# A change to a kernel

A Trainium2 kernel in Tile for eight cores. Each change is traced through the code before it is run; then its result is given, and at the end why.

## The inputs

From the reference program:

~~~python
D_MODEL = 1024
BATCH = 1
SEQ = 256
DEPTH = 2
GRID_W = 64
CTX_LEN = 256
MIX_WIDTH = 2 * D_MODEL
SSD_WIDTH = D_MODEL
SSD_HEAD_DIM = 64
SSD_HEADS = SSD_WIDTH // SSD_HEAD_DIM
SSD_GROUPS = 2
SSD_HPG = SSD_HEADS // SSD_GROUPS
SSD_STATE = 128
SSD_CHUNK = 128
CONV_K = 3
CONV_CH = SSD_WIDTH + 2 * SSD_GROUPS * SSD_STATE
GLA_HEADS = 4
GLA_V_WIDTH = MIX_WIDTH - SSD_WIDTH
GLA_K_WIDTH = GLA_V_WIDTH // 2
GLA_DK = GLA_K_WIDTH // GLA_HEADS
GLA_DV = GLA_V_WIDTH // GLA_HEADS
GLA_GATE_RANK = 16
GLA_GATE_NORM = 16.0
GLA_CHUNK = 64
D_FF = 4 * D_MODEL
EPS = 1e-6
IN_COLS = (2 * SSD_WIDTH + 2 * SSD_GROUPS * SSD_STATE + 2 * SSD_HEADS
           + 2 * GLA_K_WIDTH + 2 * GLA_V_WIDTH + 2 * GLA_GATE_RANK)
kernel_name = 'hybrid_ssd_gla_prefix_dit_block'
_drawn_inputs = setup_float32
def setup_float32(seed: int = 0) -> dict:
    key = jax.random.key(0)
    ks = jax.random.split(key, 24)
    D = D_MODEL
    f32 = jnp.float32
    def nrm(k, shape, scale):
        return jax.random.normal(k, shape, f32) * scale
    dt0 = jnp.exp(jax.random.uniform(ks[10], (DEPTH, 2, SSD_HEADS), f32)
                  * (math.log(0.1) - math.log(0.001)) + math.log(0.001))
    return {
        'x': nrm(ks[0], (BATCH, SEQ, D), 1.0),
        'c': nrm(ks[1], (BATCH, D), 1.0),
        'ctx': nrm(ks[2], (BATCH, CTX_LEN, D), 1.0),
        'c_ctx': nrm(ks[3], (D,), 1.0),
        'w_ada': nrm(ks[4], (DEPTH, D, 6 * D), 0.5 * D ** -0.5),
        'b_ada': nrm(ks[5], (DEPTH, 6 * D), 0.02),
        'norm1_g': 1.0 + nrm(ks[6], (DEPTH, D), 0.02),
        'w_in': nrm(ks[7], (DEPTH, D, IN_COLS), D ** -0.5),
        'conv_w': nrm(ks[8], (DEPTH, CONV_K, CONV_K, CONV_CH), 1.0 / CONV_K),
        'conv_b': nrm(ks[9], (DEPTH, CONV_CH), 0.02),
        'dt_bias': dt0 + jnp.log(-jnp.expm1(-dt0)),
        'a_log': jnp.log(jax.random.uniform(ks[11], (DEPTH, 2, SSD_HEADS), f32, minval=1.0, maxval=16.0)),
        'd_skip': 1.0 + nrm(ks[12], (DEPTH, 2, SSD_HEADS), 0.02),
        'ssd_norm_g': 1.0 + nrm(ks[13], (DEPTH, SSD_WIDTH), 0.02),
        'gla_w2': nrm(ks[14], (DEPTH, 2, GLA_GATE_RANK, GLA_K_WIDTH), GLA_GATE_RANK ** -0.5),
        'gla_b2': nrm(ks[15], (DEPTH, 2, GLA_K_WIDTH), 0.02),
        'gla_norm_g': 1.0 + nrm(ks[16], (DEPTH, GLA_DV), 0.02),
        'w_out': nrm(ks[17], (DEPTH, MIX_WIDTH, D), MIX_WIDTH ** -0.5),
        'norm2_g': 1.0 + nrm(ks[18], (DEPTH, D), 0.02),
        'w_ff1': nrm(ks[19], (DEPTH, D, D_FF), D ** -0.5),
        'w_ff2': nrm(ks[20], (DEPTH, D_FF, D), D_FF ** -0.5),
        'final_norm_g': 1.0 + nrm(ks[21], (D,), 0.02),
    }
def setup_float32(seed=0):
    import zlib
    import numpy as np
    out = dict(_drawn_inputs(seed))
    spreads = {}
    factors = {'norm1_g': 4.978,
     'conv_b': 26.261,
     'd_skip': 200.0,
     'ssd_norm_g': 52.018,
     'gla_b2': 8.0,
     'gla_norm_g': 26.95,
     'norm2_g': 12.348,
     'final_norm_g': 20.732}
    for name, (base, spread) in spreads.items():
        noise = np.random.default_rng([zlib.crc32(name.encode()), seed]).standard_normal(out[name].shape)
        drawn = base * np.exp(spread * noise) if base else spread * noise
        out[name] = __import__('jax').numpy.asarray(drawn.astype(out[name].dtype))
    for name, factor in factors.items():
        out[name] = (out[name] * factor).astype(out[name].dtype)
    return out
def setup_inputs():
    return {k: jnp.asarray(v).astype(jnp.bfloat16) for k, v in setup_float32(0).items()}
~~~

## The kernel

This version passes the check below. Parts that the changes do not touch are left out, as marked.

~~~python
import numpy as np
import ml_dtypes
from concourse import mybir
import concourse.bass as bass
BF = mybir.dt.bfloat16
F32 = mybir.dt.float32
U8 = mybir.dt.uint8
AF = mybir.ActivationFunctionType
OP = mybir.AluOpType
AX = mybir.AxisListType
G8 = [list(range(8))]
EPS = 1e-6
# ... lines 13 to 28 left out
def _consts():
# ... lines 30 to 44 left out
    cb = np.concatenate([ms.reshape(128, 128), rm, im] + [q.astype(np.float32) for q in sq], axis=1).astype(ml_dtypes.bfloat16)
# ... lines 46 to 48 left out
    same = (ii // 64) == (jj // 64)
# ... lines 50 to 54 left out
        self.eng, self.key, self.strict, self.pin, self.last = eng, key, strict, pin, None
# ... lines 56 to 64 left out
def bc(ap, axis, n):
    a = ap.unsqueeze(axis)
    s = list(a.shape)
    s[axis] = n
    return a.broadcast_to(s)
def kernel(tc, ins, outs):
    nc = tc.nc
    P_ = nc.gpsimd
# ... lines 73 to 75 left out
        tc.add_manual_dep(a.ins, b.ins.name, NOSYNC, reason=why)
    strict = set()
    V, S_, T_ = Eng(nc.vector, "V", strict, after), Eng(nc.scalar, "S", strict, after), Eng(nc.tensor, "T", strict, after)
# ... lines 79 to 86 left out
    ca, cb, mg = _consts()
# ... lines 88 to 90 left out
    with tc.sbuf_pool(name="per", bufs=1) as per, tc.sbuf_pool(name="wk", bufs=2) as wk, \
# ... lines 92 to 94 left out
        cur = {"s": 0}
        OWN = ("raw", "xbc", "qd", "em", "ug", "pay", "rec", "Hb", "Sb")
        def WT(shape, dt, name):
            nb = int(np.prod(shape[1:])) * (4 if dt == F32 else 2)
            if name.startswith(OWN):
                return wk.tile(shape, dt, name=name, tag=name, bufs=1)
            if nb <= 512:
                return wk.tile(shape, dt, name=name, tag=name, bufs=2)
            tag, b = ("k1", 6) if nb <= 1024 else ("k2", 4) if nb <= 2048 else ("k4", 2)
            tag += str(cur["s"])
            return wk.tile(shape, dt, name=name, tag=tag, bufs=b)
        def PS(name, dt=F32, small=False, shape=(128, 512), s=None):
            if "alt" in cur:
                cur["alt"] = s = 1 - cur["alt"]
            tag, b = ("ps0", 4) if small or (cur["s"] if s is None else s) == 0 else ("ps1", 4)
            return pp.tile(list(shape), dt, name=name, tag=tag, bufs=b)
# ... lines 111 to 119 left out
        def hold(i, prev):
            tc.add_manual_dep(i.ins, prev.ins.name, SYNC, reason="paced load")
# ... lines 122 to 160 left out
        P_.dma_start(out=rows1[0:96, :], in_=ins["b_ada"][:, :].rearrange("l (k p) -> (l k) p", p=128))
        P_.dma_start(out=rows1[96:112, :], in_=ins["norm1_g"][:, :].rearrange("l (k p) -> (l k) p", p=128))
        P_.dma_start(out=rows1[112:128, :], in_=ins["norm2_g"][:, :].rearrange("l (k p) -> (l k) p", p=128))
# ... lines 164 to 187 left out
        def load_win(l, names, held=None):
            src = ins["w_in"][l, :, :].rearrange("(k p) n -> p k n", p=128)
            for n in names:
                if n == "dt":
                    for d in range(2):
                        j = paced(Y_.dma_start(out=wdt[l][:, :, d, :], in_=src[:, :, bass.ds(pid * 2 + 2560 + 16 * d, 2)],
                                              allow_slow_non_contiguous=True))
                        if held:
                            hold(j, held)
                    continue
                if n == "ga":
                    j = paced(Y_.dma_start(out=wga[l][:], in_=src[:, :, 5664:5696]))
                else:
                    if n in ("B", "C"):
                        off = (pid // 4) * 128 + SEC[n]
                    elif n in ("q", "k"):
                        off = (pid // 2) * 128 + SEC[n]
                    else:
                        off = pid * 128 + SEC[n]
                    for q in range(l):
                        paced(Y_.dma_start(out=win[l][IDX[n]][:, 4 * q:4 * q + 4, :], in_=src[:, 4 * q:4 * q + 4, bass.ds(off, 128)]))
                    j = paced(Y_.dma_start(out=win[l][IDX[n]][:, 4 * l:8, :], in_=src[:, 4 * l:8, bass.ds(off, 128)]))
                if held:
                    hold(j, held)
        wout = []
        wf1, wf2 = [], []
        def load_wout(l, part=(0, 1), held=None):
            if len(wout) == l:
                wout.append([PT([128, 8, 1024], BF, f"wout{j}") for j in range(2)])
            for j in part:
                for q in range(8):
                    i = paced(Y_.dma_start(out=wout[l][j][:, q, :], in_=ins["w_out"][l, j * 1024 + q * 128:j * 1024 + (q + 1) * 128, :]))
                    if held:
                        hold(i, held)
        def load_f1(l, held=None):
# ... lines 223 to 228 left out
        def load_f2(l, held=None):
# ... lines 230 to 245 left out
        def alltoall(pairs, stream):
            with tc.collective(replica_groups=G8, shared_outs=[d for d, _ in pairs], sems=1, stream=stream) as cc:
                (rs,) = cc.sems
                inc = 0
                for d, sr in pairs:
                    inc += cc.remote_dma_broadcast_einops(d, sr, remote_sem=rs, rearrange="R p S f -> S p R f")
# ... lines 252 to 258 left out
        def alltoall2(dsts, srcs, stream):
            with tc.collective(replica_groups=G8, shared_outs=[d[:] for d in dsts], sems=2, stream=stream) as cc:
                incs = [cc.remote_dma_broadcast_einops(d[:], sr[:], remote_sem=rs, rearrange="R p S f -> S p R f")
# ... lines 262 to 264 left out
        def transp(rows, n, name, dt=F32):
            ps = PS("psT", BF, shape=(128, 128))
# ... lines 267 to 287 left out
        def TA(out, in_, func, **kw):
            kind = KIND[func]
            if tab["kind"] != kind:
                ld = nc.scalar.preload_act_table_set(SETN[kind])
                for f in tab["ops"]:
                    after(ld, f, "act table phase")
                if tab["load"] is not None:
                    after(ld, tab["load"], "act table phase")
                tab.update(kind=kind, load=ld, ops=[])
            i = S_.activation(out=out, in_=in_, func=func, **kw)
            after(i, tab["load"], "act table phase")
            tab["ops"].append(i)
            return i
        wsrc = PT([128, 512], BF, "wsrc")
        V.memset(wsrc[:], 0.0)
        def warm(n):
            ps = PS("warm")
            for _ in range(n):
                T_.matmul(ps[:], wsrc[:, 0:128], wsrc[:], start=True, stop=True, skip_group_check=True)
# ... lines 307 to 310 left out
        V.tensor_scalar(out=cmx[:], in0=csr[:], scalar1=-80.0, scalar2=None, op0=OP.max)
        cex = PT([128, 2], F32, "cex")
        TA(out=cex[:], in_=cmx[:], func=AF.Exp, scale=-1.0)
        cln = PT([128, 2], F32, "cln")
        TA(out=cln[:], in_=cex[:], func=AF.Ln, bias=oned[:])
        csg = PT([128, 2], F32, "csg")
        TA(out=csg[:], in_=cln[:], func=AF.Exp, scale=-1.0)
        V.tensor_tensor(out=cs[:], in0=csr[:], in1=csg[:], op=OP.mult)
        def ada_mm(ps, off, l, part, behind=None):
# ... lines 320 to 329 left out
        V.scalar_tensor_tensor(out=xsq[:], in0=xt[:], scalar=1.0, in1=xt[:], op0=OP.mult, op1=OP.mult, accum_out=xss[:])
        xln = PT([64, 1], F32, "xln")
        TA(out=xln[:], in_=xss[:], func=AF.Ln, scale=1.0 / 1024, bias=epsd[0:64, :])
        xrs = PT([64, 1], F32, "xrs")
        TA(out=xrs[:], in_=xln[:], func=AF.Exp, scale=-0.5)
        anegf = PT([128, 8], F32, "anegf")
        TA(out=anegf[:], in_=pbr[:, 1, :], func=AF.Exp)
# ... lines 337 to 339 left out
        V.tensor_scalar(out=xh[:], in0=xt[:], scalar1=xrs[:], scalar2=None, op0=OP.mult)
# ... lines 341 to 363 left out
        def ada_ex(ps, n, key, mid=None, behind=None):
# ... lines 365 to 375 left out
            def fin(l, part, off, stage=None):
# ... lines 377 to 386 left out
        def mkG(l, which):
            base = 96 + 16 * which + 8 * l
            ch = 1 if which == 0 else 4
            t = PT([128, 8, 2], F32, f"G{l}{which}")
            t1 = PT([128, 8, 2], F32, f"Gt{l}{which}")
            V.tensor_scalar(out=t1[:], in0=mod[l][:, ch, :, :], scalar1=1.0, scalar2=None, op0=OP.add)
            V.tensor_tensor(out=t[:], in0=t1[:], in1=bc(p1[:, base:base + 8], 2, 2), op=OP.mult)
            gsc[l, which] = t
# ... lines 395 to 406 left out
        p2 = transp(rows2, 38, "p2")
# ... lines 408 to 432 left out
        V.tensor_scalar(out=nb2[:], in0=p2[:, 34:38], scalar1=-1.0, scalar2=None, op0=OP.mult)
# ... lines 434 to 436 left out
        def rms_sq(s, eng="S"):
# ... lines 438 to 444 left out
        def rms_rs(sq):
            ps = PS("psn")
            for k in range(8):
                mm(ps, ps[:, 0:32], omean[0], sq[:, k, :], k == 0, k == 7)
            ln = WT([128, 32], F32, "nln")
            TA(out=ln[:], in_=ps[:, 0:32], func=AF.Ln, bias=epsd[:])
            rs = WT([128, 32], F32, "nrs")
            TA(out=rs[:], in_=ln[:], func=AF.Exp, scale=-0.5)
            return rs
        def norm_hg(s, l, which, eng="S"):
            cur["s"] = s
            if eng == "V":
                sq = rms_sq(s, eng)
            hg = WT([128, 8, 32], F32, "nhg")
            V.tensor_tensor(out=hg[:], in0=hres[s][:], in1=bc(gsc[l, which][:, :, 1 - s], 2, 32), op=OP.mult)
            return sq if eng == "V" else rms_sq(s), hg
        def norm_mod(s, l, which, sqhg, warmup=0, split=False):
            cur["s"] = s
            si = 1 - s
            sq, hg = sqhg
            rs = rms_rs(sq)
            warm(warmup)
            sh = mod[l][:, 0 if which == 0 else 3, :, si]
            h2 = WT([128, 8, 32], F32, "nh2")
            V.tensor_tensor(out=h2[:], in0=hg[:], in1=bc(rs[:], 1, 8), op=OP.mult)
            u = WT([128, 8 * 32], BF, "nu")
            V.tensor_tensor(out=u[:].rearrange("p (k t) -> p k t", k=8), in0=h2[:], in1=bc(sh, 2, 32), op=OP.add)
            if split:
                ugs = [WT([128, 4, 256], BF, "fu%d%d" % (s, q)) for q in range(2)]
                allgather2(ugs, [u[:, 128 * q:128 * q + 128] for q in range(2)], "R p (k t) -> S p k (R t)", s, dict(k=4))
                return ugs
            ug = WT([128, 8, 256], BF, "ug%d" % s)
            allgather(ug, u, "R p (k t) -> S p k (R t)", s, dict(k=8))
# ... lines 478 to 480 left out
        def steps(gen, n=100):
            s0 = cur["s"]
            for _ in range(n):
                if next(gen, "end") == "end":
                    break
            cur["s"] = s0
        TAPS = {0: [4, 3, 5], 1: [4, 0, 1, 2, 3, 5, 6, 7, 8]}
        def proj(l, ug, name, ps, off):
            o = ps[:, off:off + 256]
            for k in range(8):
                mm(ps, o, win[l][IDX[name]][:, k, :], kview(ug, k), k == 0, k == 7)
        class Conv:
# ... lines 493 to 497 left out
            def proj(a, n, eng):
                cur["s"] = a.s
                t = IDX[n]
                ps = PS("psraw")
                proj(a.l, a.ug, n, ps, 0)
                f = S_.copy if eng == "S" else V.tensor_copy
                a.first = f(out=a.raw[:, t, :], in_=ps[:, 0:256])
            def conv(a, n):
                cur["s"] = a.s
                t = IDX[n]
                ps = PS("pscv")
# ... lines 509 to 512 left out
                ov = ps[:, 0:256].rearrange("p (r c) -> p r c", r=nr)
                for i, tap in enumerate(taps):
                    dr, dc = tap // 3 - 1, tap % 3 - 1
                    r0, r1 = max(0, -dr), nr - max(0, dr)
                    c0, c1 = max(0, -dc), ncol - max(0, dc)
                    mm(ps, ov[:, r0:r1, c0:c1], diag[a.l][:, t, tap, :],
                       iv[:, r0 + dr:r1 + dr, c0 + dc:c1 + dc], i == 0, i == len(taps) - 1)
                a.cv[n] = ps
            def silu(a, n):
# ... lines 522 to 533 stand in the diff
        def phaseG(l, s, ug, g):
            cur["s"] = s
            psd = PS("psdt")
            for m in range(2):
                for k in range(8):
                    mm(psd, psd[:, m * 4:m * 4 + 4], ug[:, k, m * 128:(m + 1) * 128],
                       wdt[l][:, k, :, :].rearrange("p d h -> p (d h)"), m == 0 and k == 0, m == 1 and k == 7)
            psg = PS("psga")
# ... lines 542 to 547 left out
            V.tensor_tensor(out=dtr[:], in0=psd[:, 0:8].rearrange("p (m d h) -> p d m h", m=2, d=2),
                            in1=bc(pbr[:, 0, 4 * l:4 * l + 4].rearrange("p (d h) -> p d h", d=2), 2, 2), op=OP.add)
            dt = WT([128, 2, 2, 2], F32, "dt")
            TA(out=dt[:], in_=dtr[:], func=AF.Softplus)
            mdt = WT([128, 2, 4, 64], BF, "mdt")
            P_.tensor_tensor(out=mdt[:], in0=bc(msk, 2, 4), in1=bc(dt[:].rearrange("p d m h -> p d (m h)"), 3, 64), op=OP.mult)
            gab = WT([32, 256], BF, "gab")
            S_.copy(out=gab[:], in_=psg[0:32, 0:256])
            psl = PS("psla")
# ... lines 557 to 559 left out
            for d in range(2):
                TA(out=la[:, d, :], in_=psl[:, d * 256:(d + 1) * 256], func=AF.Softplus, scale=-1.0,
                   bias=nb2[:, 2 * l + d:2 * l + d + 1])
            g["dt"] = dt, mdt
            yield
            cur["s"] = s
            bcu = WT([128, 2, 256], F32, "bcu")
            V.tensor_tensor_scan(out=bcu[:, 0, :], data0=rm, data1=la[:, 0, :], initial=0.0, op0=OP.mult, op1=OP.add)
            V.tensor_tensor_scan(out=bcu[:, 1, ::-1], data0=rm, data1=la[:, 1, ::-1], initial=0.0, op0=OP.mult, op1=OP.add)
            g["bcu"] = bcu
        CS = {0: [0, 1, 2, 3], 1: [3, 2, 1, 0]}
        class Mix:
            def __init__(b, l, s, ug, A, G, full, prev=None):
                b.l, b.s, b.ug, b.A, b.G, b.full, b.prev = l, s, ug, A, G, full, prev
                b.nst = 4 if s == 0 else 3
            def k(b):
                cur["s"] = b.s
                psk = PS("psk")
                proj(b.l, b.ug, "k", psk, 0)
                b.psk = psk
            def kcopy(b):
                cur["s"] = b.s
                b.kt = WT([128, 256], BF, "kt")
                S_.copy(out=b.kt[:], in_=b.psk[:, 0:256])
            def q(b):
# ... lines 585 to 592 stand in the diff
                proj(b.l, b.ug, "k", psk, 0)
                proj(b.l, b.ug, "q", psk, 256)
                kqt = WT([128, 2, 256], BF, "kq")
                S_.copy(out=kqt[:].rearrange("p a t -> p (a t)"), in_=psk[:])
                b.kt, b.qt = kqt[:, 0, :], kqt[:, 1, :]
            def v(b, eng="S"):
                cur["s"] = b.s
                psv = PS("psv")
                for m in range(2):
                    for k in range(8):
                        mm(psv, psv[:, m * 128:(m + 1) * 128], b.ug[:, k, m * 128:(m + 1) * 128],
                           win[b.l][IDX["v"]][:, k, :], k == 0, k == 7)
                b.vp = WT([128, 2, 128], BF, "vp")
                (S_.copy if eng == "S" else V.tensor_copy)(out=b.vp[:], in_=psv[:, 0:256].rearrange("p (m n) -> p m n", m=2))
            def cols(b):
                b.cols1()
                b.cols2()
            def cols1(b):
                cur["s"] = b.s
                dt, b.mdt = b.G["dt"]
# ... lines 613 to 615 left out
                V.tensor_tensor(out=adt[:], in0=dt[:], in1=bc(aneg[:, 4 * b.l:4 * b.l + 4].rearrange("p (d h) -> p d h", d=2), 2, 2),
# ... lines 617 to 620 left out
                psc = PS("psc")
# ... lines 622 to 632 left out
                if b.full:
# ... lines 634 to 637 left out
                    for x, e in ((0, V), (1, P_)):
                        e.tensor_tensor(out=b.R[:, x, :, :], in0=bc(im, 1, 8), in1=bc(b.chl[:, x, :], 2, 64), op=OP.mult)
            def cols2(b):
                cur["s"] = b.s
                b.bcu = b.G["bcu"]
                b.bl = WT([128, 2, 4], F32, "bl")
# ... lines 644 to 649 stand in the diff
                                 in1=b.bcu[:].rearrange("p d (c i) -> p (d c) i", i=64), op=OP.subtract)
            def diff(b):
                cur["s"] = b.s
                psD = PS("psD")
                for x in range(2):
                    mm(psD, psD[:], sqf[:, 2, :], b.R[:, x, :, :].rearrange("p a i -> p (a i)"), x == 0, False)
                for x in range(2):
                    mm(psD, psD[:].rearrange("p (a i) -> p a i", a=8), nid[:], bc(b.chl[:, x, :], 2, 64), False, x == 1)
                b.psD = psD
            def exps(b):
                b.exps_a()
                b.exps_m()
            def exps_a(b):
                cur["s"] = b.s
                wst0 = WT([128, 8], F32, "wst0")
                TA(out=wst0[:], in_=b.dif[:], func=AF.Exp)
                b.dec = WT([128, 2, 2, 2, 2], F32, "dec")
                TA(out=b.dec[:].rearrange("p c d m h -> p (c d m h)"), in_=b.cc[:, 16:32], func=AF.Exp)
                b.gdec = WT([128, 2, 4], F32, "gdec")
                TA(out=b.gdec[:], in_=b.bl[:], func=AF.Exp, scale=-1.0 / 16)
                b.wst = WT([128, 8], F32, "wst")
                V.tensor_tensor(out=b.wst[:], in0=wst0[:], in1=b.dt[:].rearrange("p d m h -> p (d m h)"), op=OP.mult)
                b.wb = WT([128, 2, 4, 64], BF, "wb")
                P_.tensor_copy(out=b.wb[:].rearrange("p d a q -> p (d a) q"), in_=bc(b.wst[:], 2, 64))
                if b.full:
                    b.F = WT([128, 8], F32, "Fc")
                    TA(out=b.F[:], in_=b.cc[:, 0:8], func=AF.Exp)
# ... lines 677 to 683 stand in the diff
                    b.D = WT([128, 8, 64], F32, "D")
# ... lines 685 to 696 stand in the diff
                for d in range(2):
                    for m in range(2):
                        T_.transpose(pskt[:, (d * 2 + m) * 128:(d * 2 + m + 1) * 128], b.ke[:, d, m * 128:(m + 1) * 128], ident)
                keT = WT([128, 2, 2, 128], BF, "keT")
                (S_.copy if eng == "S" else V.tensor_copy)(out=keT[:].rearrange("p d m n -> p (d m n)"), in_=pskt[:])
                b.keT = keT
            def gupd(b):
                cur["s"] = b.s
                keT = b.keT
                b.psu = [PS("psu%d" % c2) for c2 in range(2)]
                for c2 in range(2):
                    sl = slice(64 * c2, 64 * c2 + 64)
                    for d in range(2):
# ... lines 710 to 738 stand in the diff
                for d in range(2):
                    for m in range(2):
                        sl = slice(m * 128, (m + 1) * 128)
                        mm(psat, psat[:, (d * 2 + m) * 128:(d * 2 + m + 1) * 128], b.ki[:, d, sl], b.qd[:, d, sl], True, True)
                b.attm = attms[b.s]
                V.copy_predicated(out=b.attm[:], mask=bc(mgl, 2, 2), data=psat[:].rearrange("p (d m i) -> p d m i", d=2, m=2))
            def tok(b, eng="S"):
                cur["s"] = b.s
                act = b.A.act
                psx = PS("psxb", BF)
                for t in range(2):
                    for m in range(2):
                        T_.transpose(psx[:, (2 * t + m) * 128:(2 * t + m + 1) * 128], act[:, t, m * 128:(m + 1) * 128], ident)
                b.xb = WT([128, 2, 2, 128], BF, "xb")
                (S_.copy if eng == "S" else V.tensor_copy)(out=b.xb[:].rearrange("p a m n -> p (a m n)"), in_=psx[:])
# ... lines 754 to 760 stand in the diff
                for c2 in range(2):
                    sl = slice(64 * c2, 64 * c2 + 64)
                    for m in range(2):
                        c = 2 * m + c2
# ... lines 765 to 771 stand in the diff
                b.pss = [PS("psst%d" % c2) for c2 in range(2)]
                for c2 in range(2):
                    sl = slice(64 * c2, 64 * c2 + 64)
                    for d in range(2):
                        for m in range(2):
                            if 2 * m + c2 in CS[d][:b.nst]:
                                mm(b.pss[c2], b.pss[c2][:, (2 * d + m) * 128:(2 * d + m + 1) * 128], b.xb[sl, 1, m, :],
                                   b.xw[sl, d, 2 * m:2 * m + 2, :].rearrange("p h q -> p (h q)"), True, True)
            def rec(b):
                cur["s"] = b.s
                Hc, b.entry, b.fin = {}, {0: {}, 1: {}}, {}
                for d in range(2):
                    Hc[d], b.entry[d][CS[d][0]] = b.prev.fin[d] if b.prev else (None, zst)
                for i in range(b.nst):
                    for d in range(2):
# ... lines 787 to 794 stand in the diff
                            for h in range(2):
# ... lines 796 to 812 stand in the diff
                    for d in range(2):
                        for m in range(2):
                            c = 2 * m + c2
                            mm(b.psyo, yo[sl, d, m, :], CT[:, c * 64:(c + 1) * 64], b.entry[d][c][:], True, True)
                b.tt = WT([128, 2, 2, 128], BF, "yt")
                V.tensor_tensor(out=b.tt[:].rearrange("p d m (h q) -> p (d m h) q", h=2),
                                in0=b.psyo[:].rearrange("p (a q) -> p a q", a=8), in1=bc(b.F[:], 2, 64), op=OP.mult)
            def y0(b):
                cur["s"] = b.s
                xsT = b.A.act[:, 0, :]
                b.psy = [PS("psy%d" % c2) for c2 in range(2)]
                for c2 in range(2):
                    mm(b.psy[c2], b.psy[c2][:, 0:128].rearrange("p (m i) -> p m i", m=2), dskd[b.l][:],
                       xsT.rearrange("p (m c i) -> p m c i", m=2, c=2)[:, :, c2, :], True, False)
                for c2 in range(2):
                    sl = slice(64 * c2, 64 * c2 + 64)
                    for h in range(2):
                        hs = slice(64 * h, 64 * h + 64)
                        for m in range(2):
                            for d in range(2):
                                mm(b.psy[c2], b.psy[c2][hs, m * 64:(m + 1) * 64], b.xb[sl, 0, m, hs], b.M[sl, d, 2 * m + h, :], False, False)
            def y1(b):
                cur["s"] = b.s
                for c2 in range(2):
                    sl = slice(64 * c2, 64 * c2 + 64)
                    for m in range(2):
                        for d in range(2):
                            if b.entry[d][2 * m + c2] is not zst:
                                mm(b.psy[c2], b.psy[c2][:, m * 64:(m + 1) * 64], b.tt[sl, d, m, :], ident[sl, sl], False, False)
                pay = b.A.pay
                for c2 in range(2):
                    zv = pay[:, :, 0, :].rearrange("p (m c e) t -> p m c e t", m=2, c=2)[:, :, c2, :, :]
                    V.tensor_tensor(out=zv, in0=b.psy[c2][:, 0:128].rearrange("p (m e t) -> p m e t", m=2, e=2), in1=zv, op=OP.mult)
            def o(b):
                cur["s"] = b.s
                pay = b.A.pay
                pso = PS("pso")
# ... lines 850 to 854 left out
                inter = [(d, c) for d in range(2) for c in CS[d] if b.gentry[d].get(c) is not None]
                for n_, (d, c) in enumerate(inter):
                    mm(pso, pso[:, c * 64:(c + 1) * 64], b.gentry[d][c][:], b.qd[:, d, c * 64:(c + 1) * 64], False, n_ == len(inter) - 1)
                S_.copy(out=pay[:, :, 1, :], in_=pso[:, 0:256].rearrange("p (r t) -> p r t", r=8))
            def send(b):
                cur["s"] = b.s
                pay = b.A.pay
                b.got = WT([128, 8, 3, 32], BF, "rec%d" % b.s)
                alltoall([(b.got[:].rearrange("p r a t -> p r (a t)"), pay[:].rearrange("p r a t -> p r (a t)"))], b.s)
        def outproj(l, s, rec, eng="S"):
            cur["s"] = s
            si = 1 - s
            ysq = WT([128, 8, 2, 32], BF, "osq")
            if eng == "S":
                S_.activation(out=ysq[:], in_=rec[:, :, 0:2, :], func=AF.Square)
            else:
                V.tensor_tensor(out=ysq[:], in0=rec[:, :, 0:2, :], in1=rec[:, :, 0:2, :], op=OP.mult)
# ... lines 872 to 880 stand in the diff
            psA = PS("psoA")
            def ssd(ct):
                cur["s"] = s
                for g in range(2):
                    for r in range(4 * g, 4 * g + 4):
                        mm(psA, psA[:, (g * 8 + ct) * 32:(g * 8 + ct + 1) * 32], wout[l][0][:, r, ct * 128:(ct + 1) * 128], hg[:, 0, r, :],
# ... lines 887 to 891 left out
            pst = PS("psos")
# ... lines 893 to 898 left out
            TA(out=lns[:], in_=pv, func=AF.Ln, bias=epsd[:])
            rs = WT([128, 6, 32], F32, "ors")
            TA(out=rs[:], in_=lns[:], func=AF.Exp, scale=-0.5)
# ... lines 902 to 908 left out
            def m_hn():
                V.tensor_tensor(out=hn[:].rearrange("p (g s) t -> p g s t", g=4),
                                in0=hg[:, 1, :, :].rearrange("p (g s) t -> p g s t", g=4), in1=bc(rs[:, 2:6, :], 2, 2), op=OP.mult)
            def m_ta():
                V.tensor_tensor(out=ta[:], in0=psA[:].rearrange("p (g k t) -> p g k t", g=2, k=8), in1=bc(rs[:, 0:2, :], 2, 8), op=OP.mult)
            for f in (m_ta, m_hn) if eng == "V" else (m_hn, m_ta):
# ... lines 915 to 917 left out
            gate = bc(mod[l][:, 2, :, si], 2, 32)
# ... lines 919 to 922 left out
            ps = PS("psop")
            for ct in range(8):
                yield
                cur["s"] = s
                for r in range(8):
                    mm(ps, ps[:, ct * 32:(ct + 1) * 32], wout[l][1][:, r, ct * 128:(ct + 1) * 128], hn[:, r, :], r == 0, r == 7)
# ... lines 929 to 931 left out
            V.tensor_tensor(out=tmp[:], in0=ps[:, 0:256].rearrange("p (k t) -> p k t", k=8), in1=gate, op=OP.mult)
            V.tensor_tensor(out=hres[s][:], in0=tb[:], in1=tmp[:], op=OP.add)
        class Ffn:
# ... lines 935 to 941 left out
            def up(f, ct, ks=range(8)):
                cur["s"] = f.s
                if ks[0] == 0:
                    f.pf[ct] = PS("psf1")
                for k in ks:
                    mm(f.pf[ct], f.pf[ct][:, 0:256], wf1[f.l][:, k, ct * 128:(ct + 1) * 128], kview(f.u2, k), k == 0, k == 7)
                if ks[-1] == 7:
                    rl = WT([128, 256], BF, "rl")
                    S_.activation(out=rl[:], in_=f.pf[ct][:, 0:256], func=AF.Relu)
                    f.last = V.tensor_tensor(out=f.hid[:, ct, :], in0=rl[:], in1=f.pf[ct][:, 0:256], op=OP.mult)
            def down(f, c2, ks=range(4)):
                cur["s"] = f.s
                if f.snds is None:
# ... lines 955 to 964 left out
                if ks[-1] == 3:
                    for ci in range(2):
# ... lines 967 to 972 left out
                        else:
                            f.last = V.tensor_scalar(out=o, in0=i_, scalar1=g_, scalar2=None, op0=OP.mult)
# ... lines 975 to 981 left out
            def fin(f):
                cur["s"] = f.s
                ps, w = PS("psrs"), f.w
                for q in range(f.nsp):
                    for r in range(8):
                        mm(ps, ps[:, w * q:w * q + w], ident, f.rcvs[q][:, r, :], r == 0, r == 7)
                V.tensor_tensor(out=hres[f.s][:], in0=ps[:, 0:256].rearrange("p (k t) -> p k t", k=8), in1=hres[f.s][:], op=OP.add)
# ... lines 989 to 1001 left out
        a0, a1 = [Conv(0, s, ug[s]) for s in range(2)]
        b0 = Mix(0, 0, ug[0], a0, G0[0], True)
        b1 = Mix(0, 1, ug[1], a1, G0[1], True, b0)
        strict.update("TY")
        pace["n"] = 3
        load_wout(0)
# ... lines 1008 to 1012 left out
        steps(gG[0], 1)
        steps(gG[1], 1)
        b0.kq()
        steps(gG[0])
        steps(gG[1])
        b0.v()
        b0.cols()
        b1.cols()
        b1.kq()
        b1.v()
        a0.proj("xs", "S")
        b0.diff()
        a0.proj("B", "S")
        b1.diff()
        a0.proj("C", "S")
        b0.exps()
        b1.exps()
        b0.gstates()
        a1.proj("xs", "S")
        b0.gupd()
        b0.gatt()
        b0.grec()
        for n in ("xs", "B", "C"):
            a0.conv(n)
            a0.silu(n)
        a1.proj("B", "S")
        b0.tok()
        b0.cb()
        a0.zr()
        b0.states()
        b0.rec()
        a1.proj("C", "S")
        psa = PS("psada", small=True)
        ada_mm(psa, 0, 0, 1)
        ada0 = ada_ex(psa, 64, "b", behind=b0.pool)
        a1.conv("xs")
        a1.silu("xs")
        a1.conv("B")
# ... lines 1051 to 1084 stand in the diff
        sh = norm_hg(0, 0, 1)
        psa = PS("psada", small=True)
        ada_mm(psa, 0, 1, 0)
        g1 = outproj(0, 1, b1.got)
        steps(g1, 1)
        u2c = norm_mod(0, 0, 1, sh)
        steps(g1, 1)
        ada_mm(psa, 32, 1, 1)
        ada1 = ada_ex(psa, 96, "c", behind=b1.pool)
        steps(g1)
# ... lines 1095 to 1106 left out
        steps(dg, 2)
        fc.down(2)
        steps(dg, 1)
# ... lines 1110 to 1112 left out
        mkG(1, 0)
        ada1(1, 1, 32)
        mkG(1, 1)
        for ct in range(3):
            fl.up(ct)
        fc.fin()
# ... lines 1119 to 1121 left out
        for c2 in range(4):
            fl.down(c2)
            steps(dg, 1 + c2 % 2)
        fl.send()
        steps(dg)
# ... lines 1127 to 1129 left out
        bC = Mix(1, 0, ugc, aC, Gc, False)
        steps(gC, 1)
        bC.k()
        steps(gC, 1)
        bC.kcopy()
        bC.cols1()
        fl.fin()
        sh = norm_hg(1, 1, 0, "V")
        steps(gC)
        bC.cols2()
        bC.v("S")
        ugl = norm_mod(1, 1, 0, sh)
        aC.proj("xs", "V")
        aC.proj("B", "V")
        bC.exps()
        aC.conv("xs")
        aC.conv("B")
# ... lines 1147 to 1197 stand in the diff
        steps(outproj(1, 1, bL.got))
        warm(4)
        f = Ffn(1, 1, norm_mod(1, 1, 1, norm_hg(1, 1, 1), 7, True))
        for h in range(2):
            for ct in range(4):
                f.up(ct, range(4 * h, 4 * h + 4))
# ... lines 1204 to 1210 left out
        warm(6)
        f.fin()
        sq = WT([128, 8, 4, 32], BF, "fsq")
        S_.activation(out=sq[:, :, 0:2, :], in_=bc(hres[1][:], 2, 2), func=AF.Square)
        V.tensor_tensor(out=sq[:, :, 2:4, :], in0=bc(hres[1][:], 2, 2), in1=bc(hres[1][:], 2, 2), op=OP.mult)
        hg = WT([128, 8, 32], BF, "nhg")
        V.tensor_tensor(out=hg[:], in0=hres[1][:], in1=bc(p2[:, 0:8], 2, 32), op=OP.mult)
        pst = PS("psft")
        for k in range(8):
            mm(pst, pst[:, 0:1], sq[:, k, :, :].rearrange("p q t -> p (q t)"), omean[0][:, 0:1], k == 0, k == 7)
        pso = PS("psfo", BF)
        for k in range(8):
            q = k // 2
            T_.transpose(pso[32 * q:32 * q + 32, (k % 2) * 128:(k % 2) * 128 + 128], hg[:, k, :], ident, tile_position=(0, 32 * q))
        lnf = WT([128, 1], F32, "lnf")
        TA(out=lnf[:], in_=pst[:, 0:1], func=AF.Ln, bias=epsd[:])
        rsf = WT([128, 1], F32, "rsf")
        TA(out=rsf[:], in_=lnf[:], func=AF.Exp, scale=-0.5)
        fo = PT([128, 256], BF, "fo")
        V.tensor_scalar(out=fo[:], in0=pso[:, 0:256], scalar1=rsf[:], scalar2=None, op0=OP.mult)
        fg = PT([128, 8, 256], BF, "fg")
        allgather(fg, fo, "R p f -> S p R f", 1)
# ... lines 1233 to 1235 left out
~~~

## The check

Each version is built for the chip and then run in the instruction-level simulator with its race detector on. The run must end, and the outputs must be finite and agree with the reference within bounds. A version can fail by a data race, a semaphore race, a deadlock, NaN or inf, wrong values, a read of memory that it has not written, or a refusal by the build. The simulator fills memory that was never written with NaN and refuses most reads of bytes that still belong to an earlier tile. Tile gives a tile its slot at its first write; tiles of one tag take their slots in the order in which the code first writes them, while other ready work may be reordered; a deadlock over slots is found when the kernel is built. The race detector takes semaphore waits and drains, with what follows from them, as order. Queue order serves between TensorE's matmuls and transposes, except in the row-tile case below; on another engine it does not order a compute instruction's write after an earlier compute instruction's read, whatever the distance. It also counts as data races, when nothing orders them, two engines on one PSUM bank and 32-partition quadrant, reads included; two matmuls from different row tiles of one tiling mode into one bank and quadrant; and two Pool instructions in which different Q7 cores both read or both write the same 16 partitions, the cores being counted from each operand's start partition. A wait on an engine's compute instruction covers its earlier compute instructions. Most reads of SBUF or PSUM bytes last written under another tensor's name are refused, padding included.

## Change 1, to the kernel above

~~~diff
--- before.py
+++ after.py
@@ -522,12 +522,18 @@
                 cur["s"] = a.s
                 t = IDX[n]
                 TA(out=a.act[:, t, :], in_=a.cv[n][:, 0:256], func=AF.Silu, bias=p2[:, 28 + 2 * t + a.l:29 + 2 * t + a.l])
-            def zr(a, s=None):
+            def zr(a, s=None, act=True):
                 cur["s"] = a.s
                 a.pay = WT([128, 8, 3, 32], BF, "pay%d" % a.s)
                 ps = PS("pszr", s=s)
                 proj(a.l, a.ug, "z", ps, 0)
                 proj(a.l, a.ug, "r", ps, 256)
+                a.pszr = ps
+                if act:
+                    a.zact()
+            def zact(a):
+                cur["s"] = a.s
+                ps = a.pszr
                 TA(out=a.pay[:, :, 0:3:2, :].rearrange("p r a t -> p a r t"),
                    in_=ps[:].rearrange("p (a r t) -> p a r t", a=2, r=8), func=AF.Silu)
         lastG = {}
@@ -585,8 +591,11 @@
                 cur["s"] = b.s
                 psq = PS("psq")
                 proj(b.l, b.ug, "q", psq, 0)
+                b.psq = psq
+            def qcopy(b):
+                cur["s"] = b.s
                 b.qt = WT([128, 256], BF, "qt")
-                S_.copy(out=b.qt[:], in_=psq[:, 0:256])
+                S_.copy(out=b.qt[:], in_=b.psq[:, 0:256])
             def kq(b):
                 cur["s"] = b.s
                 psk = PS("pskq")
@@ -644,6 +653,10 @@
                 bcu4 = b.bcu[:].rearrange("p d (c i) -> p d c i", i=64)
                 V.tensor_copy(out=b.bl[:, 0, :], in_=bcu4[:, 0, :, 63])
                 V.tensor_copy(out=b.bl[:, 1, :], in_=bcu4[:, 1, :, 0])
+                if not b.full:
+                    b.nbl = WT([128, 2, 4], F32, "nbl")
+                    V.tensor_scalar(out=b.nbl[:], in0=b.bl[:], scalar1=-1.0 / 16, scalar2=None, op0=OP.mult)
+                    return
                 b.dd = WT([128, 2, 256], F32, "gdd")
                 P_.tensor_tensor(out=b.dd[:].rearrange("p d (c i) -> p (d c) i", i=64),
                                  in0=bc(b.bl[:].rearrange("p d c -> p (d c)"), 2, 64),
@@ -677,7 +690,13 @@
                     b.ki = WT([128, 2, 256], BF, "gei")
                     TA(out=b.ki[:], in_=b.bcu[:], func=AF.Exp, scale=1.0 / 16)
                 b.ke = WT([128, 2, 256], BF, "gee")
-                TA(out=b.ke[:], in_=b.dd[:], func=AF.Exp, scale=-1.0 / 16)
+                if b.full:
+                    TA(out=b.ke[:], in_=b.dd[:], func=AF.Exp, scale=-1.0 / 16)
+                else:
+                    for d in range(2):
+                        for c in range(4):
+                            sl = slice(64 * c, 64 * c + 64)
+                            TA(out=b.ke[:, d, sl], in_=b.bcu[:, d, sl], func=AF.Exp, scale=1.0 / 16, bias=b.nbl[:, d, c:c + 1])
                 if b.full:
                     b.qd = WT([128, 2, 256], BF, "qd%d" % b.s)
                     TA(out=b.qd[:], in_=b.bcu[:], func=AF.Exp, scale=-1.0 / 16, bias=lnq[:])
@@ -685,12 +704,15 @@
                     S_.activation(out=b.D[:].rearrange("p a i -> p (a i)"), in_=b.psD[:], func=AF.Relu, scale=-1.0)
                     b.M = WT([128, 2, 4, 64], BF, "em%d" % b.s)
                     TA(out=b.M[:].rearrange("p d a i -> p (d a) i"), in_=b.D[:], func=AF.Exp, scale=-1.0)
-            def exps_m(b):
-                V.tensor_tensor(out=b.ke[:], in0=bc(b.kt[:], 1, 2), in1=b.ke[:], op=OP.mult)
-                if b.full:
+            def exps_m(b, part=0, eng=None):
+                if part in (0, 1):
+                    V.tensor_tensor(out=b.ke[:], in0=bc(b.kt[:], 1, 2), in1=b.ke[:], op=OP.mult)
+                if b.full and part in (0, 1):
                     V.tensor_tensor(out=b.ki[:], in0=bc(b.kt[:], 1, 2), in1=b.ki[:], op=OP.mult)
+                if b.full and part in (0, 2):
                     V.tensor_tensor(out=b.qd[:], in0=bc(b.qt[:], 1, 2), in1=b.qd[:], op=OP.mult)
-                    V.tensor_tensor(out=b.M[:], in0=b.M[:], in1=b.mdt[:], op=OP.mult)
+                if b.full and part in (0, 3):
+                    (eng or V).tensor_tensor(out=b.M[:], in0=b.M[:], in1=b.mdt[:], op=OP.mult)
             def gstates(b, eng="S"):
                 cur["s"] = b.s
                 pskt = PS("pskt", BF)
@@ -710,29 +732,33 @@
                         for m in range(2):
                             mm(b.psu[c2], b.psu[c2][:, (2 * d + m) * 128:(2 * d + m + 1) * 128], keT[sl, d, m, :], b.vp[sl, m, :],
                                True, True)
-            def grec(b):
-                cur["s"] = b.s
-                Hc, b.gentry, b.gfin = {}, {0: {}, 1: {}}, {}
-                for d in range(2):
-                    Hc[d], b.gentry[d][CS[d][0]] = b.prev.gfin[d] if b.prev else (None, None)
-                for i in range(b.nst):
+            def grec(b, part=0):
+                cur["s"] = b.s
+                if part != 2:
+                    b.gHc, b.gentry, b.gfin = {}, {0: {}, 1: {}}, {}
+                    for d in range(2):
+                        b.gHc[d], b.gentry[d][CS[d][0]] = b.prev.gfin[d] if b.prev else (None, None)
+                for i in range(b.nst) if part == 0 else range(1) if part == 1 else range(1, b.nst):
                     for d in range(2):
                         c = CS[d][i]
                         last = b.s == 0 and i == 3
+                        H = b.gHc[d]
+                        u = b.psu[c % 2][:, (2 * d + c // 2) * 128:(2 * d + c // 2 + 1) * 128]
                         Hn = WT([128, 128], F32, "S%d%d" % (d, last))
-                        u = b.psu[c % 2][:, (2 * d + c // 2) * 128:(2 * d + c // 2 + 1) * 128]
-                        if Hc[d] is None:
+                        if H is None:
                             V.tensor_copy(out=Hn[:], in_=u)
                         else:
-                            V.scalar_tensor_tensor(out=Hn[:], in0=Hc[d][:], scalar=b.gdec[:, d, c:c + 1], in1=u,
+                            V.scalar_tensor_tensor(out=Hn[:], in0=H, scalar=b.gdec[:, d, c:c + 1], in1=u,
                                                    op0=OP.mult, op1=OP.add)
+                        b.gHc[d] = Hn[:]
+                        if not (b.full or last):
+                            continue
                         Hb = WT([128, 128], BF, "Sb%d%d%d" % (d, i, b.s))
                         b.pool = P_.tensor_copy(out=Hb[:], in_=Hn[:])
-                        Hc[d] = Hn
                         if i + 1 < 4:
                             b.gentry[d][CS[d][i + 1]] = Hb
                         if last:
-                            b.gfin[d] = (Hn, Hb)
+                            b.gfin[d] = (Hn[:], Hb)
             def gatt(b):
                 cur["s"] = b.s
                 psat = PS("psat")
@@ -754,7 +780,7 @@
                 b.xw = WT([128, 2, 4, 64], BF, "xw")
                 V.tensor_tensor(out=b.xw[:].rearrange("p d a q -> p d (a q)"), in0=bc(b.xb[:, 0, :, :].rearrange("p m n -> p (m n)"), 1, 2),
                                 in1=b.wb[:].rearrange("p d a q -> p d (a q)"), op=OP.mult)
-            def cb(b):
+            def cb(b, eng=None):
                 cur["s"] = b.s
                 act = b.A.act
                 pscb = PS("pscb")
@@ -765,7 +791,7 @@
                         mm(pscb, pscb[sl, m * 64:(m + 1) * 64], act[:, 1, c * 64:(c + 1) * 64], act[:, 2, c * 64:(c + 1) * 64], True, True)
                 cbs = WT([128, 2, 2, 64], BF, "cbs")
                 S_.copy(out=cbs[:], in_=bc(pscb[:, 0:128].rearrange("p (m i) -> p m i", m=2), 2, 2))
-                V.tensor_tensor(out=b.M[:].rearrange("p d a i -> p d (a i)"), in0=b.M[:].rearrange("p d a i -> p d (a i)"),
+                (eng or V).tensor_tensor(out=b.M[:].rearrange("p d a i -> p d (a i)"), in0=b.M[:].rearrange("p d a i -> p d (a i)"),
                                 in1=bc(cbs[:].rearrange("p m h i -> p (m h i)"), 1, 2), op=OP.mult)
             def states(b):
                 cur["s"] = b.s
@@ -787,8 +813,8 @@
                         c = CS[d][i]
                         H = Hc[d]
                         last = b.s == 0 and i == 3
+                        u = b.pss[c % 2][:, (2 * d + c // 2) * 128:(2 * d + c // 2 + 1) * 128]
                         Hn = WT([128, 128], F32, "H%d%d" % (d, last))
-                        u = b.pss[c % 2][:, (2 * d + c // 2) * 128:(2 * d + c // 2 + 1) * 128]
                         if H is None:
                             V.tensor_copy(out=Hn[:], in_=u)
                         else:
@@ -796,17 +822,19 @@
                                 hs = slice(64 * h, 64 * h + 64)
                                 V.scalar_tensor_tensor(out=Hn[:, hs], in0=H[:, hs], scalar=b.dec[:, c % 2, d, c // 2, h:h + 1],
                                                        in1=u[:, hs], op0=OP.mult, op1=OP.add)
+                        Hc[d] = Hn[:]
+                        if not (b.full or last):
+                            continue
                         Hb = WT([128, 128], BF, "Hb%d%d%d" % (d, i, b.s))
                         b.pool = P_.tensor_copy(out=Hb[:], in_=Hn[:])
-                        Hc[d] = Hn
                         if i + 1 < 4:
                             b.entry[d][CS[d][i + 1]] = Hb
                         if last:
-                            b.fin[d] = (Hn, Hb)
-            def yo(b):
+                            b.fin[d] = (Hn[:], Hb)
+            def yo(b, s=None):
                 cur["s"] = b.s
                 CT = b.A.act[:, 2, :]
-                b.psyo = PS("psyo")
+                b.psyo = PS("psyo", s=s)
                 yo = b.psyo[:].rearrange("p (d m n) -> p d m n", d=2, m=2)
                 for c2 in range(2):
                     sl = slice(64 * c2, 64 * c2 + 64)
@@ -872,9 +900,10 @@
             hg = WT([128, 2, 8, 32], BF, "ohg")
             V.tensor_tensor(out=hg[:, 0, :, :], in0=rec[:, :, 0, :], in1=bc(p2[:, 8 + 8 * l:16 + 8 * l], 2, 32), op=OP.mult)
             og = WT([128, 8, 32], BF, "oog")
-            V.tensor_tensor(out=og[:], in0=rec[:, :, 1, :], in1=rec[:, :, 2, :], op=OP.mult)
+            W = P_ if eng == "V" else V
+            W.tensor_tensor(out=og[:], in0=rec[:, :, 1, :], in1=rec[:, :, 2, :], op=OP.mult)
             for h in range(2):
-                V.tensor_scalar(out=hg[:, 1, h::2, :], in0=og[:, h::2, :], scalar1=p2[:, 24 + 2 * l + h:25 + 2 * l + h],
+                W.tensor_scalar(out=hg[:, 1, h::2, :], in0=og[:, h::2, :], scalar1=p2[:, 24 + 2 * l + h:25 + 2 * l + h],
                                 scalar2=None, op0=OP.mult)
             yield
             cur["s"] = s
@@ -1051,34 +1080,36 @@
         a1.silu("B")
         b0.y0()
         b0.yo()
+        strict.update("VS")
         b1.gstates()
         a1.conv("C")
         a1.silu("C")
+        ada0(0, 1, 0, 0)
         b0.y1()
         b0.o()
         b0.send()
         win_alloc(1)
-        load_win(1, ("dt", "ga", "k", "v", "xs", "B", "q", "C", "z", "r"))
+        load_win(1, ("dt", "ga", "k", "v", "xs", "B", "q", "C"))
+        b1.tok()
+        ada0(0, 1, 0, 1)
+        mkG(0, 1)
         b1.gupd()
+        b1.cb(P_)
+        b1.states()
+        a1.zr(act=False)
+        b1.rec()
         b1.gatt()
+        g0 = outproj(0, 0, b0.got, "V")
+        a1.zact()
+        steps(g0, 2)
+        b1.y0()
+        b1.yo(0)
         b1.grec()
-        a1.zr()
-        strict.update("VS")
-        g0 = outproj(0, 0, b0.got, "V")
         steps(g0, 1)
-        b1.tok()
-        b1.cb()
-        steps(g0, 1)
-        b1.states()
-        b1.rec()
-        ada0(0, 1, 0, 0)
-        steps(g0, 8)
-        b1.y0()
-        b1.yo()
-        steps(g0, 1)
+        steps(g0, 7)
+        b1.y1()
+        steps(g0, 2)
         b1.o()
-        b1.y1()
-        ada0(0, 1, 0, 1)
         b1.send()
         steps(g0)
         mkG(0, 1)
@@ -1147,51 +1178,56 @@
         bC.gstates("V")
         aC.silu("xs")
         aC.silu("B")
-        warm(2)
+        bC.gupd()
+        bC.tok("V")
+        warm(1)
         aL, gL = Conv(1, 1, ugl), phaseG(1, 1, ugl, Gl)
         bL = Mix(1, 1, ugl, aL, Gl, True, bC)
         steps(gL, 1)
-        bL.k()
+        bC.states()
         steps(gL, 1)
-        load_wout(1, (0, 1), S_.last)
+        load_win(1, ("z", "r"), S_.last)
+        load_wout(1)
         load_f1(1)
         load_f2(1)
+        bL.cols1()
+        bL.k()
         bL.kcopy()
-        bL.cols1()
-        bC.gupd()
-        bC.tok("V")
-        aL.proj("xs", "V")
         steps(gL)
         bL.cols2()
+        bC.grec()
+        aL.proj("xs", "V")
         aL.proj("B", "V")
-        bC.states()
-        bL.q()
         bL.diff()
-        bC.grec()
+        bC.rec()
+        bL.exps_a()
+        bL.exps_m(3, P_)
+        bL.v("S")
         aL.conv("xs")
         aL.conv("B")
-        bL.exps_a()
-        bC.rec()
-        aL.proj("C", "V")
         aL.silu("xs")
         aL.silu("B")
-        bL.v("V")
-        bL.exps_m()
+        bL.exps_m(1)
+        bL.q()
         bL.tok()
-        bL.gstates()
+        bL.gstates("S")
+        bL.qcopy()
+        aL.proj("C", "S")
+        bL.exps_m(2)
+        bL.states()
+        bL.gupd()
+        bL.rec()
         aL.conv("C")
         aL.silu("C")
-        bL.states()
-        bL.gupd()
-        bL.gatt()
-        bL.rec()
-        bL.cb()
-        bL.grec()
+        bL.cb(P_)
+        bL.grec(1)
         aL.zr()
         bL.yo()
+        bL.grec(2)
+        bL.gatt()
         bL.y0()
+        bL.y1()
         bL.o()
-        bL.y1()
         del cur["alt"]
         bL.send()
         warm(5)
~~~

### Trace

1. Hunks in order.
 - `zr` splits into matmuls and `zact` (Silu of `pszr` into `pay`).
 - `q` splits off `qcopy`.
 - `cols2` returns early when not full, with new tile `nbl`.
 - `exps_a`: eight biased Exps make `ke` when not full.
 - `exps_m` takes `part` and `eng`.
 - `grec` takes `part`, keeps `b.gHc`, and skips `Hb` for non-full, non-last steps.
 - `cb` takes an engine; `rec` gets the same skip; `yo` takes `s`.
 - `outproj` moves `og` and half of `hg` to Pool when `eng == "V"`.
 - Layer 0: reordering, `strict.update("VS")` earlier, `z`/`r` loads deferred, an extra `mkG(0, 1)`.
 - Layer 1: reordering, with `z`/`r` loaded there.

2. Is `pay` written before use? `a1.zr(act=False)` only creates the tile and fills `pszr`. `a1.zact()` writes planes 0 and 2. `b1.y1()` multiplies plane 0 later, `b1.o()` writes plane 1, then `b1.send()` reads. All three planes are written before the send.

3. Non-full `ke`. The old value is exp(-(bl-bcu)/16). The new one is exp(bcu/16 + nbl) with `nbl` = -bl/16, the same value. Chunk c covers columns 64c to 64c+63, and `nbl[:, d, c:c + 1]` is a [128,1] fp32 SBUF bias, which ScalarE accepts. Does the early `return` drop anything else? The only statement after it is the one making `dd`, which only the full branch of `exps_a` now reads.

4. `exps_m`. Part 0 does all four products as before. In layer 1, part 3 (`M *= mdt` on Pool) follows `exps_a`, which wrote `M`; part 1 follows `kcopy`; part 2 follows `qcopy`. `gstates` comes after part 1, `gatt` after parts 1 and 2, `cb(P_)` after part 3. Each operand on Pool (`M`, `mdt`, `cbs`) is an SBUF tile from `WT`, starting at partition 0, so each Q7 core keeps to its own partitions.

5. `grec` for bC (s=0, nst=4, not full). At i=0..2 `Hn` is made and `Hb` skipped; at i=3, `last` is true and `gfin[d]` is set. bL then takes `gHc` and `gentry[d][CS[d][0]]` from it. bL with part 1 runs i=0 and part 2 runs i=1,2, so entries for CS[d][1..3] exist. `b.gHc` survives because initialisation is under `part != 2`. Tags `S00`/`S10` have two buffers and each tile is read only by the next step and its Pool copy. bC's missing middle entries are read by nobody: bC has no `o` or `y1`. `rec` follows the same path, and `H[:, hs]` now slices an AP instead of a tile.

6. PSUM tag `ps1` in layer 0, four slots. First-write order: pskt, pscv(C), psx, psu0, psu1, pscb, pss0, pss1, pszr, psat, psy0, psy1, pso. psu0/psu1 stay live to `b1.grec()`, late. At pss1 the live set is psu0, psu1, pss0, pss1, once psx and the others are copied out. pszr is then a fifth: does it wait for ever? It needs pss0 or pss1 back, which `b1.rec()` reads, later in the code.

7. Follow that wait. TensorE is strict and stops at pszr. The V instructions of `b1.rec()` need pss (matmuls already issued), `dec` from exps, and b0's `fin`. The third `Hn` of `H00` needs the Pool copy of the first, which needs only that `Hn`. Pool's `cb(P_)` product needs `cbs`, copied by S from pscb, whose matmuls precede pszr. No V or S instruction ahead of these reads something written after pszr, so the slots come free; no cycle.

8. Next, psat: psu0, psu1, pszr, psat make four. psy0 and psy1 need psat (freed by `copy_predicated` in `gatt`) and pszr (freed by `zact`), both earlier in V and S order than the g0 work. In `ps0`, g0 has at most psA, psos, psop in its printed lines; `b1.yo(0)` makes four. After `grec` frees psu, pso fits.

9. Reuse of a psu bank with row tiles: `gupd` writes all four chunks, but nst=3 reads three per direction. The last matmul into psu0 is d=1, m=1, chunk 2; into psu1, d=1, m=1, chunk 3. CS[1] = 3,2,1 reads both, so V's wait covers every earlier matmul in those banks before reuse.

10. Layer 1: with `alt`, PS calls alternate tags, overriding `s`. Taking a yield after psg as the step calls suggest, number from `aC.conv("xs")`=1: pskt 3, psu 4,5, psx 6, warm 7, psd 8, psg 9, pss 10,11, psl 12, psc 13, psk 14, psraw 15,16, psD 17. At 14 the evens hold psu0, pss0, psl, psk: four at most. At 15 the odds hold at most psu1, pss1, psc, psraw, and `bC.grec()` precedes it. Later: psq 21 waits for `qcopy` beside pskt 23; pss 25,26 and psu 27,28; pscb 30, pszr 31, psyo 32, psat 33, psy 34,35, pso 36. Each tag has four or fewer, and no long-lived tile is read only after a fifth is needed. A parity shift would not change the split of each psu/pss pair.

11. SBUF tag `k11` (six): in layer 1 at `xw` the live tiles are wb, ki, ke, xb, xw, with mdt possibly the sixth. `keT` then needs wb or mdt back; wb was read by `xw` on V, mdt by Pool after `exps_a`. Neither waits for keT. In layer 0: wb, ki, keT, xb, xw, five.

12. Pool in `outproj`: `og`, `rec`, `hg` are SBUF. `p2` comes from `transp` and is used to the end; its copy is left out. A [P,1] pointer scalar on Pool's `tensor_scalar`: the Trainium skill does not say otherwise, and no printed line forbids it. Pool waits on `b0.got`, but the b0 send precedes it on every core.

13. `mkG(0, 1)` now runs twice. `PT` is called again with `G01` and `Gt01`. `load_wout` already calls `PT` with `wout0` for both layers, so a repeated name is accepted. Nobody reads the first G01 after replacement; `norm_hg(0, 0, 1)` uses the second, equal one. `ada0` stages 0 and 1 both precede the first `mkG` and g0's gate.

14. Loads: `z`, `r` of layer 1 are issued on Y after `steps(gL, 1)`, before `aL.zr()` reads them under the same tile. The hold on `S_.last` names an already issued instruction. `load_wout(1)` follows in Y order and waits for layer 0 readers.

15. Act tables: `zact` (Silu) comes before g0's Ln/Exp in code, so `tab` keeps the phases ordered. Earlier strict V/S adds order only along the code, which steps 7 and 8 found free of cycles.

16. No fault is established. The riskiest access is pszr's first write with all four `ps1` slots taken; `b1.rec()` closes it, as its reads of pss depend on nothing later. The forecast is a pass, with residual risk in unseen lines of `outproj`, `ada_ex` and `PT`.

Verdict before the run: it passes the check (chance of passing: 85 in 100).

### Result

The version passed the check.

## Why change 1 passed

A near version deadlocked:

~~~text
concourse.bass_interp.DeadlockException: Deadlock detected!
Tile psyo_1211 (needed by I-1212, InstMatmult from kernel.py::59) is waiting for a slot of tag 'ps1' of pool 'ps' (bufs=4); all of that tag's slots are held by psu0_1085, psu1_1086, psy0_1191, psy1_1192.
If the tiles on a line above must be live at the same time, raise bufs= for their tag or give some of them another tag.
Core 0, ins I-1213, InstMatmult from kernel.py::59 deadlocked waiting for instruction I-1212, InstMatmult from kernel.py::59 to start in instruction I-1213
Core 0, ins I-1214, InstMatmult from kernel.py::59 deadlocked waiting for instruction I-1213, InstMatmult from kernel.py::59 to start in instruction I-1214
[cut]
~~~

From that version to this one:

~~~diff
--- before.py
+++ after.py
@@ -832,8 +832,8 @@
                         if last:
                             b.fin[d] = (Hn[:], Hb)
-            def yo(b):
+            def yo(b, s=None):
                 cur["s"] = b.s
                 CT = b.A.act[:, 2, :]
-                b.psyo = PS("psyo")
+                b.psyo = PS("psyo", s=s)
                 yo = b.psyo[:].rearrange("p (d m n) -> p d m n", d=2, m=2)
                 for c2 in range(2):
@@ -1104,5 +1104,5 @@
         steps(g0, 2)
         b1.y0()
-        b1.yo()
+        b1.yo(0)
         b1.grec()
         steps(g0, 1)
~~~

The tightest place is tag `ps1` (four slots) in layer 0, between `b1.y0()` and `b1.grec()`. There `psu0` and `psu1` are still unread, because `b1.grec()` comes later, and `psy0` and `psy1` stay open until `b1.y1()`. All four slots are taken.

`b1.yo(0)` passes `s=0` to `PS("psyo", s=s)`, so `psyo` takes a slot of `ps0`. The matmuls run, V multiplies `psyo` into `b.tt`, and then `b1.grec()` reads the psu banks and frees them.

The near version called `b1.yo()`, which put `psyo` in `ps1`. Its message names this state: `psyo_1211` waits for a slot of `ps1`, held by `psu0_1085`, `psu1_1086`, `psy0_1191` and `psy1_1192`.

The code closes the cycle. `strict.update("VS")` keeps V in code order, so grec's reads of psu stand behind the `b.tt` product, which needs `psyo`. `y1`, which releases psy, needs that same `b.tt`. I-1213 and I-1214 are merely queued behind I-1212.

The deciding rule is tag capacity: a tile waits for a slot at its first write, and the slot must be freeable without that tile. The message shows the waiting tile and the four holders; the code shows the order. The near version gave no program.

On a chip. No chip run of this version is shown, and a pass in the simulator leaves that open.

The trace in hindsight. The forecast was right. Step 8 decided it, though only in part. It counted "psu0, psu1, pszr, psat make four", handed two slots to `psy0` and `psy1`, and placed `b1.yo(0)` in `ps0`. It did not say that a fifth `ps1` tile there would have locked.

Step 16 ranked `pszr` as riskiest. That wait is real and `b1.rec()` does end it, but the near version died at `psyo`.



The recount of steps 6, 8 and 10 agrees. Step 10 leaned on a yield in left-out lines; steps 12, 13 and 14 leaned on unseen parts of `transp`, `PT` and `paced`. The pass settles for the simulator the doubts on Pool's `tensor_scalar` with a pointer scalar and the repeated `G01` name.

To carry over. When a strict engine order is moved earlier and calls are reordered, list at each first write who holds the tag's slots, and check that the instructions freeing one do not stand behind a reader of the waiting tile.
